# A change to a kernel

A Trainium2 kernel in Tile for eight cores. Each change is traced through the code before it is run; then its result is given, and at the end why.

## The inputs

From the reference program:

~~~python
D_MODEL = 1024
BATCH = 1
SEQ = 1024
DEPTH = 1
GRID_W = 64
CTX_LEN = 256
EPS = 1e-6
RG_WIDTH = D_MODEL
RG_BLOCKS = 16
RG_BLOCK = RG_WIDTH // RG_BLOCKS
RG_C = 8.0
CONV_W = 4
CONV_PAD_LEFT = 2
ML_WIDTH = D_MODEL
ML_HEADS = 4
ML_HEAD_DIM = ML_WIDTH // ML_HEADS
ML_QKV_BLOCK = 4
ML_CHUNK = 64
N_IN = 2 * RG_WIDTH + 2 * ML_WIDTH + 2 * D_MODEL
D_FF = int(math.ceil(8 * D_MODEL / 3 / 256)) * 256
kernel_name = "hybrid_rglru_mlstm_dit_block"
~~~

## The kernel

This version passes the check below. Parts that the changes do not touch are left out, as marked.

~~~python
from contextlib import ExitStack
import ml_dtypes
import numpy as np
import concourse.bass as bass
import concourse.tile as tile
from concourse import mybir
from concourse.libnrt import CoreAddress, get_dma_mask_from_physical, logical_to_physical_core_id
BF = mybir.dt.bfloat16
F32 = mybir.dt.float32
FR = mybir.dt.float32r
AF = mybir.ActivationFunctionType
ALU = mybir.AluOpType
AX = mybir.AxisListType
# ... lines 14 to 17 left out
EPS = 1e-6
# ... lines 19 to 45 left out
        before = p[:, None] < p[None, :]
# ... lines 47 to 57 left out
def kernel(tc, ins, outs):
    nc = tc.nc
    V, S, P, T, Y = nc.vector, nc.scalar, nc.gpsimd, nc.tensor, nc.sync
    pid = nc.partition_id()
# ... lines 62 to 69 left out
    with es:
        ps = es.enter_context(tc.psum_pool(name="ps", bufs=8))
        K = es.enter_context(tc.sbuf_pool(name="keep", bufs=1))
        es.enter_context(tc.manual_schedule(engines={ET.PE, ET.Activation, ET.DVE, ET.Pool}))
        A = es.enter_context(tc.sbuf_pool(name="arena", bufs=1))
        def bank(dt=F32, shape=None):
            return ps.tile(shape or [128, 512], dt, name="bank", tag="bank")
        def at(kb, shape, dt, name, bufs=None):
            return A.tile(shape, dt, name=name, offset=int(kb * 1024), bufs=bufs)
        def exchange(dst, src, stream, **pat):
            with tc.collective(replica_groups=GROUP, shared_outs=[dst], sems=1, stream=stream) as cc:
                (r,) = cc.sems
                inc = cc.remote_dma_broadcast_einops(dst, src, remote_sem=r, **pat)
                cc.wait_inc(r, inc, acquire=[dst])
        hp = pid // 2
        cst = K.tile([128, 288], BF, name="cst")
        S.dma_start(out=cst[:], in_=t_cs[:, :])
        identb, onesb, bmask = cst[:, 0:128], cst[:, 128:256], cst[:, 256:288]
# ... lines 88 to 91 left out
        vb = K.tile([128, 128], BF, name="vb")
        V.memset(vb[:], 0.0)
        rgw = at(41, [128, 2, 2, 128], BF, "rgw")
        V.memset(rgw[:], 0.0)
        epsf = K.tile([128, 1], F32, name="epsf")
        V.memset(epsf[:], EPS)
        ss = K.tile([128, 3], F32, name="ss")
        V.memset(ss[:], 1.0)
        onesf = K.tile([128, 128], F32, name="onesf")
# ... lines 101 to 106 stand in the diff
        xv = ins["x"][0].rearrange("(r c) e -> c r e", c=64)
        Y.dma_start(out=x_t[:], in_=xv[bass.ds(pid * 8, 8), :, :])
        wmA = at(24, [128, 8, 256], BF, "wmA")
        wmv = ins["w_mod"][0].rearrange("(k p) n -> p k n", p=128)
        Y.dma_start(out=wmA[:], in_=wmv[:, :, bass.ds(pid * 256, 256)])
        Y.dma_start(out=va[16:18, :], in_=ins["b_mod"][0, bass.ds(pid * 256, 256)].rearrange("(k p) -> k p", p=128))
        Y.dma_start(out=va[18:26, :], in_=ins["norm1_g"][0].rearrange("(k p) -> k p", p=128))
        xa = at(0, [128, 10, 1024], BF, "xa")
        win = ins["w_in"][0].rearrange("(k p) n -> p k n", p=128)
        w1 = at(28, [128, 8, 256], BF, "w1")
        identf = K.tile([128, 128], F32, name="identf")
        for s in range(10):
            if s == 2:
                Y.dma_start(out=identf[:], in_=t_ci[:, :])
            if s == 4:
                Y.dma_start(out=w1[:], in_=win[:, :, bass.ds(hp * 256 + 2048, 256)])
# ... lines 123 to 141 stand in the diff
                for b in range(2):
                    Y.dma_start(
# ... lines 144 to 146 left out
        for g, nm in enumerate(("rg_wa", "rg_wx")):
# ... lines 148 to 153 left out
        Y.dma_start(out=gbias[:, 0:1], in_=ins["ml_bi"][0, 0, :].partition_broadcast(128))
        Y.dma_start(out=gbias[:, 1:2], in_=ins["ml_bf"][0, 0, :].partition_broadcast(128))
        dcf = at(44, [128, 368], F32, "dcf")
        Y.dma_start(out=dcf[:], in_=t_cf[bass.ds(d * 128, 128), :])
        dcb = at(46, [128, 512], BF, "dcb")
        Y.dma_start(out=dcb[:], in_=t_cb[bass.ds(d * 128, 128), :])
        Y.dma_start(out=va2[0:4, :], in_=ins["b_mod"][0, bass.ds(pid * 512 + 2048, 512)].rearrange("(k p) -> k p", p=128))
        Y.dma_start(out=va2[4:12, :], in_=ins["norm2_g"][0].rearrange("(k p) -> k p", p=128))
        Y.dma_start(out=va2[12:20, :], in_=ins["final_norm_g"][:].rearrange("(k p) -> k p", p=128))
        ub = at(136, [128, 2, 1288], FR, "ub")
# ... lines 164 to 185 stand in the diff
                for k in range(8):
                    T.matmul(pm[:, 2 * j : 2 * j + 2], wt[:, k, j * 128 : (j + 1) * 128], sil[:, k, :], start=(k == 0), stop=(k == 7))
            V.tensor_tensor(
                dst.rearrange("p (j c) -> p j c", c=2),
                pm[:, 0 : 2 * nj].rearrange("p (j c) -> p j c", c=2),
                vA[:, brow : brow + nj].unsqueeze(2).to_broadcast([128, nj, 2]),
# ... lines 192 to 198 stand in the diff
                T.transpose(pt[:, k, :], xa[:, s, k * 128 : k * 128 + 128], identb)
            (V.tensor_copy if s % 2 else S.copy)(gat32[:, :, 128 * s : 128 * s + 128], pt[:])
        mods(wmA, 2, mmine[:, 0:4], 16)
# ... lines 202 to 211 stand in the diff
        V.tensor_copy(mvt[:], mall[:, :, 0:4])
        mv = mvt[:].rearrange("p r (i c) -> p (r i) c", c=2)
        g1n, g2n, gfn = vA[:, 18:26], vA[:, 36:44], vA[:, 44:52]
        s1 = K.tile([128, 8, 2], F32, name="s1")
        for c in range(2):
            V.scalar_tensor_tensor(s1[:, :, c], mv[:, 8:16, c], 1.0, g1n, op0=ALU.add, op1=ALU.mult)
        shb = K.tile([128, 8, 2], BF, name="shb")
        wl = at(116, [128, 8, 384], FR, "wl")
        wc = at(128, [128, 8, 256], FR, "wc")
        wcr = at(169.25, [128, 8, 128], FR, "wcr")
# ... lines 222 to 227 left out
        rsb = at(183.5, [128, 1280], F32, "rsb")
        for h in range(2):
            o = bank()
# ... lines 231 to 283 stand in the diff
                P.tensor_tensor(
                    bdn[:, q, b],
                    w4[:, q, b, :].unsqueeze(1).to_broadcast([128, 32, 4]),
# ... lines 287 to 291 left out
        for g in range(2):
            for b in range(2):
                for q in range(3):
                    P.tensor_scalar(
# ... lines 296 to 298 left out
                        None,
# ... lines 300 to 337 stand in the diff
            T.matmul(pg[:, 32 * b : 32 * b + 16], bdt[:, 2 + b, :], wgf[:, 1, b, :], start=False, stop=True)
            T.matmul(pg[:, 32 * b + 16 : 32 * b + 32], bdt[:, 4 + b, :], wgf[:, 2, b, :], start=True, stop=True)
        gxu = K.tile([128, 64], BF, name="gxu")
        V.tensor_copy(gxu[:], pg[:, 0:64])
        pqk = bank()
# ... lines 343 to 354 stand in the diff
            if len(sent) > 1:
                tc.add_manual_dep(
                    t.ins, sent[-2].ins.name, mybir.DependencyInfo(mybir.DependencyClass.Sync, mybir.DependencyReason.DATA), reason="at most two bulk pieces in flight"
                )
            sent.append(t)
        def mat(kb, nm, name):
            t = at(kb, [128, 8, 1024], BF, name)
            for h in range(4):
                bulk(t[:, 2 * h : 2 * h + 2], ins[nm][0].rearrange("(k p) n -> p k n", p=128)[:, 2 * h : 2 * h + 2])
            return t
# ... lines 365 to 374 left out
        def ffn_out(j):
            n = 4 if j < 5 else 2
            t = at(gofs[j], [128, n, 1024], BF, f"wfo{j}")
            for a in range(0, n, 2):
                r0 = 512 * j + 128 * a
# ... lines 380 to 428 stand in the diff
        pvl = bank(BF, [128, 128])
        T.transpose(pvl[:], va2[:], identb)
# ... lines 431 to 438 stand in the diff
                T.matmul(pb2[:, 2 * b : 2 * b + 2], w2[:, k, b, :], shb[:, k, :], start=(k == 0), stop=(k == 7))
        bias2 = K.tile([128, 4], F32, name="bias2")
# ... lines 441 to 516 stand in the diff
        gs = K.tile([128, 20], F32, name="gs")
        V.tensor_reduce(gs[:], gpa[:].rearrange("p r f -> p f r"), axis=AX.X, op=ALU.add)
# ... lines 519 to 523 left out
        S.activation(sp[:], sp[:], AF.Exp, scale=-1.0)
        S.activation(sp[:], sp[:], AF.Ln, bias=1.0)
        S.activation(kap[:], kap[:], AF.Ln, bias=1.0)
# ... lines 527 to 569 stand in the diff
        V.scalar_tensor_tensor(Gr[:, 1, :], Gr[:, 2, :], dcf[0:10, 367:368], Gr[:, 1, :], op0=ALU.add, op1=ALU.max)
# ... lines 571 to 576 stand in the diff
        V.tensor_copy(Ml[:], om[:, 0:10])
        mx = at(193.25, [128, 10, 10], F32, "mx")
        V.tensor_tensor(mx[:], pbm, Mend[:].unsqueeze(1).to_broadcast([128, 10, 10]), op=ALU.add)
# ... lines 580 to 585 stand in the diff
        V.tensor_tensor(Mt[:], Mp[:], Ml[:], op=ALU.max)
        nMt = K.tile([128, 10], F32, name="nMt")
        V.tensor_scalar(nMt[:], Mt[:], -1.0, None, op0=ALU.mult)
        D = K.tile([128, 4, 10], F32, name="D")
        V.tensor_tensor(D[:, 1], Gc[:], Mi[:], op=ALU.subtract)
        V.tensor_tensor(D[:, 0], Mp[:], Mt[:], op=ALU.subtract)
# ... lines 592 to 604 stand in the diff
                c = 2 + 4 * hh + n
                T.matmul(o[:, n * 128 : (n + 1) * 128], nMt[:, c : c + 1].to_broadcast([128, 128]), identf[:], start=False, stop=(n == 3))
# ... lines 607 to 612 stand in the diff
                for b in range(2):
                    T.matmul(
                        sc[:, n * 128 : (n + 1) * 128],
                        xc[:, b, 256 + c * 128 : 256 + (c + 1) * 128],
                        qt[:, b, c * 128 : (c + 1) * 128],
                        start=(b == 0),
                        stop=(b == 1),
                    )
            o = bank()
            for n in range(4):
                T.matmul(o[:, n * 128 : (n + 1) * 128], D[:, 0, 2 + 4 * hh + n : 3 + 4 * hh + n].to_broadcast([128, 128]), identf[:], start=True, stop=True)
# ... lines 624 to 657 stand in the diff
                        V.scalar_tensor_tensor(Cn[:, b, :], Cp[:, b, :], D[:, 3, bass.ds(n, 1)], o[:, 0:257], op0=ALU.mult, op1=ALU.add)
            if i >= 2:
                m = n - 2
                oi = bank()
# ... lines 662 to 680 stand in the diff
            hdd[0][:, 256:1280].rearrange("p (r s c) -> p s c r", s=8, c=8),
# ... lines 682 to 689 stand in the diff
            for hh in range(2):
                lat_proj(2 + g, hh)
        bal2 = at(189.5, [128, 8, 2, 128], BF, "bal2")
        exchange(bal2[:].rearrange("p r a t -> p r (a t)"), bun2[:].rearrange("p s a t -> p s (a t)"), "bundle2", rearrange="R p S f -> S p R f")
        for j in range(8):
            ffn_in(j)
# ... lines 696 to 700 left out
        gate1h = K.tile([128, 8], F32, name="gate1h")
# ... lines 702 to 704 left out
        V.tensor_tensor(hsum[:].rearrange("p h a n -> p h (a n)"), H[:, 0::2, :], H[:, 1::2, :], op=ALU.add)
        st = at(176.75, [128, 4, 6], F32, "st")
        ag = at(177.0, [128, 4, 2], F32, "ag")
# ... lines 708 to 713 stand in the diff
        V.reciprocal(hr[:], hr[:])
# ... lines 715 to 718 left out
        for h in range(2):
            o = bank(BF, [128, 4, 128])
            for m in range(4):
                mm = 4 * h + m
# ... lines 723 to 725 left out
        mix = at(136.0, [128, 8, 128], BF, "mix")
        mrg = at(138.0, [128, 8, 128], F32, "mrg")
        for h in range(2):
            o = bank()
            for m in range(4):
                mm = 4 * h + m
# ... lines 732 to 736 left out
        for h in range(2):
            o = bank()
            for m in range(4):
                mm = 4 * h + m
# ... lines 741 to 747 left out
        x1 = at(154.25, [128, 8, 128], F32, "x1")
        sqb = at(158.25, [128, 8, 128], BF, "sqb")
# ... lines 750 to 761 stand in the diff
        ffn_out(3)
# ... lines 763 to 811 left out
        for mm in range(8):
# ... lines 813 to 820 left out
        with tc.collective(replica_groups=GROUP, shared_outs=[oall[:]], sems=1, stream="out") as cc:
            (r,) = cc.sems
            for arm in tc.SwitchCoreId([ET.Pool]):
# ... lines 824 to 827 left out
                cc.remote_dma(oall[:, me, :], fin[:], remote_sem=r, pid=to.pnc, routing_id=to.rid, dma_engine_mask=masks[me])
                if me == 0:
                    cc.wait_inc(r, sum(bin(q).count("1") for q in masks), acquire=[oall[:]])
# ... lines 831 to 833 left out
~~~

## The check

Each version is built for the chip and then run in the instruction-level simulator with its race detector on. The run must end, and the outputs must be finite and agree with the reference within bounds. A version can fail by a data race, a semaphore race, a deadlock, NaN or inf, wrong values, a read of memory that it has not written, or a refusal by the build. The simulator fills memory that was never written with NaN and refuses most reads of bytes that still belong to an earlier tile. Tile gives a tile its slot at its first write; tiles of one tag take their slots in the order in which the code first writes them, while other ready work may be reordered; a deadlock over slots is found when the kernel is built. The race detector takes semaphore waits and drains, with what follows from them, as order. Queue order serves between TensorE's matmuls and transposes, except in the row-tile case below; on another engine it does not order a compute instruction's write after an earlier compute instruction's read, whatever the distance. It also counts as data races, when nothing orders them, two engines on one PSUM bank and 32-partition quadrant, reads included; two matmuls from different row tiles of one tiling mode into one bank and quadrant; and two Pool instructions in which different Q7 cores both read or both write the same 16 partitions, the cores being counted from each operand's start partition. A wait on an engine's compute instruction covers its earlier compute instructions. Most reads of SBUF or PSUM bytes last written under another tensor's name are refused, padding included.

## Change 1, to the kernel above

~~~diff
--- before.py
+++ after.py
@@ -101,6 +101,11 @@
         V.memset(onesf[:], 1.0)
         S.dma_start(out=va[0:8, :], in_=ins["c"][0].rearrange("(k p) -> k p", p=128))
         S.dma_start(out=va[8:16, :], in_=ins["c_ctx"][:].rearrange("(k p) -> k p", p=128))
+        S.dma_start(out=vb[0:4, :], in_=ins["rg_conv_w"][0])
+        for b in range(2):
+            S.dma_start(out=vb[4 + 4 * b : 8 + 4 * b, :], in_=ins["ml_conv_w"][0, :, bass.ds(hp * 256 + b * 128, 128)])
+        S.dma_start(out=vb[12:13, :], in_=ins["rg_conv_b"][:, :])
+        S.dma_start(out=vb[13:15, :], in_=ins["ml_conv_b"][0, bass.ds(hp * 256, 256)].rearrange("(b n) -> b n", b=2))
         dum = K.tile([128, 1], F32, name="dum")
         S.activation(dum[:], epsf[:], AF.Silu)
         x_t = at(175.25, [128, 1024], BF, "x_t")
@@ -123,19 +128,13 @@
             Y.dma_start(out=xa[:, s, :], in_=xv[8 * s : 8 * s + 8, :, :] if s < 8 else ins["ctx"][0, 128 * (s - 8) : 128 * (s - 7), :])
         w1r = at(156.25, [128, 8, 128], BF, "w1r")
         Y.dma_start(out=w1r[:], in_=win[:, :, bass.ds(pid * 128, 128)])
-        Y.dma_start(out=vb[19:21, :], in_=ins["rg_lambda"][0])
-        for b in range(2):
-            Y.dma_start(out=vb[4 + 4 * b : 8 + 4 * b, :], in_=ins["ml_conv_w"][0, :, bass.ds(hp * 256 + b * 128, 128)])
-        Y.dma_start(out=vb[13:15, :], in_=ins["ml_conv_b"][0, bass.ds(hp * 256, 256)].rearrange("(b n) -> b n", b=2))
-        Y.dma_start(out=vb[0:4, :], in_=ins["rg_conv_w"][0])
-        Y.dma_start(out=vb[12:13, :], in_=ins["rg_conv_b"][:, :])
-        Y.dma_start(out=vb[15:17, :], in_=ins["rg_ba"][0])
-        Y.dma_start(out=vb[17:19, :], in_=ins["rg_bx"][0])
-        Y.dma_start(out=vb[21:22, :], in_=ins["ml_norm_g"][:, :])
-        Y.dma_start(out=vb[22:23, :], in_=ins["ml_skip"][:, :])
+        for r0, nm in ((15, "rg_ba"), (17, "rg_bx"), (19, "rg_lambda")):
+            P.dma_start(out=vb[r0 : r0 + 2, :], in_=ins[nm][0])
+        P.dma_start(out=vb[21:22, :], in_=ins["ml_norm_g"][:, :])
+        P.dma_start(out=vb[22:23, :], in_=ins["ml_skip"][:, :])
         w4 = K.tile([128, 3, 2, 4], BF, name="w4")
         for q, nm in enumerate(("ml_wq", "ml_wk", "ml_wv")):
-            Y.dma_start(out=w4[:, q], in_=ins[nm][0, bass.ds(hp * 64, 64)].rearrange("(b n) i o -> (n i) b o", b=2))
+            P.dma_start(out=w4[:, q], in_=ins[nm][0, bass.ds(hp * 64, 64)].rearrange("(b n) i o -> (n i) b o", b=2))
         wgt = K.tile([128, 2, 2, 3, 2, 4], BF, name="wgt")
         for g, nm in enumerate(("ml_wi", "ml_wf")):
             for q in range(2):
@@ -164,22 +163,17 @@
         rb = at(188.5, [128, 1288], BF, "rb")
         z8 = K.tile([128, 8], F32, name="z8")
         P.memset(z8[:], 0.0)
-        for t in (ub[:, 0], ub[:, 1], rb[:]):
-            P.tensor_copy(t[:, 0:2], z8[:, 0:2])
-            P.tensor_copy(t[:, 1026:1029], z8[:, 0:3])
-            P.tensor_copy(t[:, 1285:1288], z8[:, 0:3])
         pv = bank(BF, [128, 128])
         T.transpose(pv[:], va[:], identb)
         junk = at(173.25, [128, 1024], BF, "junk")
-        V.scalar_tensor_tensor(junk[:], x_t[:], 1.0, x_t[:], op0=ALU.mult, op1=ALU.mult, accum_out=ss[:, 0:1])
+        V.scalar_tensor_tensor(junk[:], x_t[:], 1.0 / 1024, x_t[:], op0=ALU.mult, op1=ALU.mult, accum_out=ss[:, 0:1])
         vA = K.tile([128, 128], F32, name="vA")
         V.tensor_copy(vA[:, 0:26], pv[:, 0:26])
         sil = K.tile([128, 8, 2], BF, name="sil")
         S.activation(sil[:].rearrange("p k c -> p c k"), vA[:, 0:16].rearrange("p (c k) -> p c k", c=2), AF.Silu)
         mmine = K.tile([128, 5], F32, name="mmine")
         rs = mmine[:, 4:5]
-        S.activation(rs, ss[:, 0:1], AF.Sqrt, scale=1.0 / 1024, bias=epsf[:])
-        V.reciprocal(rs, rs)
+        P.tensor_scalar(rs, ss[:, 0:1], EPS, -0.5, op0=ALU.add, op1=ALU.pow)
         def mods(wt, nj, dst, brow):
             pm = bank()
             for j in range(nj):
@@ -192,7 +186,7 @@
                 op=ALU.add,
             )
         gat32 = at(48, [128, 8, 1280], FR, "gat32")
-        gat = at(88, [128, 8, 1280], BF, "gat")
+        gat = at(88, [128, 8, 1024], BF, "gat")
         def xtile(s):
             pt = bank(BF, [128, 8, 128])
             for k in range(8):
@@ -202,10 +196,10 @@
         mall = K.tile([128, 8, 5], F32, name="mall")
         exchange(mall[:], mmine[:], "mods", repeat="R p f -> S p R f")
         wmB = at(161.25, [128, 8, 512], BF, "wmB")
-        P.dma_start(out=wmB[:], in_=wmv[:, :, bass.ds(pid * 512 + 2048, 512)])
+        Y.dma_start(out=wmB[:], in_=wmv[:, :, bass.ds(pid * 512 + 2048, 512)])
         w2 = at(108, [128, 8, 4, 128], BF, "w2")
         for b, base in enumerate((1024, 3072, 4096, 5120)):
-            P.dma_start(out=w2[:, :, b, :], in_=win[:, :, bass.ds(pid * 128 + base, 128)])
+            Y.dma_start(out=w2[:, :, b, :], in_=win[:, :, bass.ds(pid * 128 + base, 128)])
         for s in range(6):
             xtile(s)
         mvt = K.tile([128, 8, 4], F32, name="mvt")
@@ -231,53 +225,69 @@
             for r_ in range(4):
                 T.matmul(o[:, r_ * 128 : (r_ + 1) * 128], mall[:, 4 * h + r_, 4:5].to_broadcast([128, 128]), identf[:], start=True, stop=True)
             S.copy(rsb[:, 512 * h : 512 * h + 512], o[:])
+        for k in range(8):
+            P.tensor_scalar(wc[:, k], w1[:, k], s1[:, k, 1:2], 0.0, op0=ALU.mult, op1=ALU.add)
         pb = bank()
         for b in range(2):
             for k in range(8):
                 T.matmul(pb[:, 2 * b : 2 * b + 2], w1[:, k, b * 128 : b * 128 + 128], shb[:, k, :], start=(k == 0), stop=(k == 7))
         bias = K.tile([128, 3, 2], F32, name="bias")
         V.tensor_copy(bias[:, 0:2], pb[:, 0:4].rearrange("p (j c) -> p j c", c=2))
+        def pads(t, bi):
+            for lo, hi, c in ((0, 2, 0), (1026, 1027, 0), (1027, 1029, 1), (1285, 1288, 1)):
+                P.tensor_scalar(t[:, lo:hi], z8[:, 0 : hi - lo], bi[:, c : c + 1], None, op0=ALU.subtract)
+        pads(ub[:, 0], bias[:, 0])
+        pads(ub[:, 1], bias[:, 1])
         def gat_scale(eng, k):
-            eng.tensor_tensor(gat[:, k, :], gat32[:, k, :], rsb[:], op=ALU.mult)
-        def evac(o, hh):
-            n = 256 if hh == 2 else 512
-            t = at(191.25, [128, 512], F32, "ev", bufs=2)
-            V.tensor_tensor(t[:, 0:n], o[:, 0:n], rsb[:, 512 * hh : 512 * hh + n], op=ALU.mult)
-            return t[:, 0:n]
+            eng.tensor_tensor(gat[:, k, :], gat32[:, k, 0:1024], rsb[:, 0:1024], op=ALU.mult)
         def proj(b, hh):
             n = 256 if hh == 2 else 512
             o = bank()
             for k in range(8):
                 w = wl[:, k, b * 128 : b * 128 + 128] if hh < 2 else wc[:, k, b * 128 : b * 128 + 128] if b < 2 else wcr[:, k, :]
                 T.matmul(o[:, 0:n], w, gat32[:, k, 512 * hh : 512 * hh + n], start=(k == 0), stop=(k == 7))
-            t = evac(o, hh)
-            bi = bias[:, b, (1 if hh == 2 else 0) : (2 if hh == 2 else 1)]
+            r_ = rsb[:, 512 * hh : 512 * hh + n]
             if hh == 2:
-                dst = ub[:, b, 1029:1285] if b < 2 else rb[:, 1029:1285]
-                S.activation(dst, t, AF.Identity, bias=bi)
+                V.tensor_tensor(ub[:, b, 1029:1285] if b < 2 else rb[:, 1029:1285], o[:, 0:n], r_, op=ALU.mult)
             elif b < 2:
-                S.activation(ub[:, b, 2 + 512 * hh : 2 + 512 * hh + 512], t, AF.Identity, bias=bi)
+                V.tensor_tensor(ub[:, b, 2 + 512 * hh : 2 + 512 * hh + 512], o[:], r_, op=ALU.mult)
             else:
                 dst = rb[:, 2:1026].rearrange("p (r c) -> p c r", c=64)[:, 32 * hh : 32 * hh + 32, :]
-                S.activation(dst, t.rearrange("p (c r) -> p c r", r=16), AF.Identity, bias=bi)
+                V.tensor_tensor(dst, o[:].rearrange("p (c r) -> p c r", r=16), r_.rearrange("p (c r) -> p c r", r=16), op=ALU.mult)
         proj(0, 0)
         for s in range(6, 8):
             xtile(s)
         proj(1, 0)
+        proj(0, 1)
         for s in range(8, 10):
             xtile(s)
-        for k in range(8):
-            S.activation(wc[:, k], w1[:, k], AF.Copy, scale=s1[:, k, 1:2])
         for s in range(8, 10):
-            V.scalar_tensor_tensor(junk[:], xa[:, s, :], 1.0, xa[:, s, :], op0=ALU.mult, op1=ALU.mult, accum_out=ss[:, s - 7 : s - 6])
+            S.activation(junk[:], xa[:, s, :], AF.Square, scale=1.0 / 32, accum_out=ss[:, s - 7 : s - 6])
         rsc = K.tile([128, 2], F32, name="rsc")
-        S.activation(rsc[:], ss[:, 1:3], AF.Sqrt, scale=1.0 / 1024, bias=epsf[:])
-        V.reciprocal(rsc[:], rsc[:])
+        P.tensor_scalar(rsc[:], ss[:, 1:3], EPS, -0.5, op0=ALU.add, op1=ALU.pow)
+        proj(1, 1)
         pvb = bank(BF, [128, 128])
         T.transpose(pvb[:], vb[:], identb)
         vB = K.tile([128, 128], F32, name="vB")
         V.tensor_copy(vB[:], pvb[:])
         rgcb, mlcb = vB[:, 12:13], vB[:, 13:15]
+        cdm = at(32, [128, 2, 4, 128], FR, "cdm")
+        for b in range(2):
+            for j in range(4):
+                V.tensor_scalar(cdm[:, b, j, :], identb, vB[:, 4 + 4 * b + j : 5 + 4 * b + j], None, op0=ALU.mult)
+        pb = bank()
+        for k in range(8):
+            T.matmul(pb[:, 0:2], w1r[:, k, :], shb[:, k, :], start=(k == 0), stop=(k == 7))
+        V.tensor_copy(bias[:, 2], pb[:, 0:2])
+        o = bank()
+        for r_ in range(2):
+            T.matmul(o[:, r_ * 128 : (r_ + 1) * 128], rsc[:, r_ : r_ + 1].to_broadcast([128, 128]), identf[:], start=True, stop=True)
+        S.copy(rsb[:, 1024:1280], o[:, 0:256])
+        wsum = K.tile([128, 3], F32, name="wsum")
+        V.tensor_reduce(wsum[:], vB[:, 0:12].rearrange("p (q j) -> p q j", j=4), axis=AX.X, op=ALU.add)
+        cbias = K.tile([128, 3, 2], F32, name="cbias")
+        for b in range(3):
+            V.tensor_scalar(cbias[:, b], bias[:, b], wsum[:, (1 + b) % 3 : (1 + b) % 3 + 1], mlcb[:, b : b + 1] if b < 2 else rgcb, op0=ALU.mult, op1=ALU.add)
         bdn = at(37, [128, 3, 2, 32, 4], BF, "bdn")
         for q in range(3):
             for b in range(2):
@@ -300,38 +310,57 @@
                         op0=ALU.mult,
                     )
         wgf = wgo[:].rearrange("p q b h d g -> p q b (h d g)")
+        for k in range(8):
+            P.tensor_scalar(wl[:, k, 256:384], w1r[:, k], s1[:, k, 0:1], 0.0, op0=ALU.mult, op1=ALU.add)
+        for k in range(8):
+            P.tensor_scalar(wcr[:, k], w1r[:, k], s1[:, k, 1:2], 0.0, op0=ALU.mult, op1=ALU.add)
+        pads(rb, bias[:, 2])
         cdr = at(36, [128, 4, 128], BF, "cdr")
         for j in range(4):
-            P.tensor_scalar(cdr[:, j, :], identb, vB[:, j : j + 1], None, op0=ALU.mult)
+            P.tensor_scalar(cdr[:, j, :], identb, vB[:, j : j + 1], 0.0, op0=ALU.mult, op1=ALU.add)
         xT = K.tile([128, 8, 128], BF, name="xT")
         P.tensor_copy(xT[:], gat32[:, :, bass.ds(pid * 128, 128)])
-        proj(0, 1)
-        cdm = at(32, [128, 2, 4, 128], FR, "cdm")
+        proj(0, 2)
+        proj(1, 2)
+        def conv(buf, i, seg):
+            o = bank()
+            base, n = (1027, 256) if seg == 2 else (512 * seg, 512)
+            for j in range(4):
+                T.matmul(o[:, 0:n], cdr[:, j, :] if i == 0 else cdm[:, i - 1, j, :], buf[:, base + j : base + j + n], start=(j == 0), stop=(j == 3))
+            return o, n
+        segpos = {0: 256, 1: 768, 2: 0}
+        xc = at(146.25, [128, 2, 1280], FR, "xc")
+        xcb = at(156.25, [128, 2, 1280], BF, "xcb")
+        ubb = at(26, [128, 2, 1288], BF, "ubb")
+        def mlconv(b, seg):
+            o, n = conv(ub[:, b], 1 + b, seg)
+            p0 = segpos[seg]
+            S.activation(xc[:, b, p0 : p0 + n], o[:, 0:n], AF.Silu, bias=cbias[:, b, (1 if seg == 2 else 0) : (2 if seg == 2 else 1)])
+            V.tensor_copy(xcb[:, b, p0 : p0 + n], xc[:, b, p0 : p0 + n])
+        def upos(c):
+            return 1029 + 128 * c if c < 2 else 2 + 128 * (c - 2)
+        def gate_half(part):
+            pgt = bank()
+            for c in range(10):
+                for b in range(2):
+                    src = xcb[:, b, c * 128 : (c + 1) * 128] if part == 0 else ubb[:, b, upos(c) : upos(c) + 128]
+                    T.matmul(pgt[:, c * 16 : c * 16 + 16], src, gxu[:, 32 * b + 16 * part : 32 * b + 16 * part + 16], start=(b == 0), stop=(b == 1))
+            return pgt[:, 0:160].rearrange("p (c s g) -> p s c g", s=8, g=2)
         for b in range(2):
-            for j in range(4):
-                V.tensor_scalar(cdm[:, b, j, :], identb, vB[:, 4 + 4 * b + j : 5 + 4 * b + j], None, op0=ALU.mult)
-        o = bank()
-        for r_ in range(2):
-            T.matmul(o[:, r_ * 128 : (r_ + 1) * 128], rsc[:, r_ : r_ + 1].to_broadcast([128, 128]), identf[:], start=True, stop=True)
-        S.copy(rsb[:, 1024:1280], o[:, 0:256])
-        for k in range(6):
-            gat_scale(P, k)
-        S.activation(dum[:], epsf[:], AF.Silu)
-        proj(0, 2)
+            V.tensor_scalar(ubb[:, b, 2:1026], ub[:, b, 2:1026], bias[:, b, 0:1], None, op0=ALU.add)
+        for b in range(2):
+            mlconv(b, 0)
+            mlconv(b, 1)
+        for b in range(2):
+            V.tensor_scalar(ubb[:, b, 1029:1285], ub[:, b, 1029:1285], bias[:, b, 1:2], None, op0=ALU.add)
         pbt = bank(BF, [128, 6, 128])
         for q in range(3):
             for b in range(2):
                 T.transpose(pbt[:, 2 * q + b, :], bd[q][b], identb)
         bdt = at(38.5, [128, 6, 128], BF, "bdt")
-        V.tensor_copy(bdt[:], pbt[:])
-        proj(1, 1)
-        pb = bank()
-        for k in range(8):
-            T.matmul(pb[:, 0:2], w1r[:, k, :], shb[:, k, :], start=(k == 0), stop=(k == 7))
-        V.tensor_copy(bias[:, 2], pb[:, 0:2])
-        for k in range(8):
-            V.tensor_scalar(wl[:, k, 256:384], w1r[:, k], s1[:, k, 0:1], None, op0=ALU.mult)
-        proj(1, 2)
+        S.copy(bdt[:], pbt[:])
+        for b in range(2):
+            mlconv(b, 2)
         pg = bank()
         for b in range(2):
             T.matmul(pg[:, 32 * b : 32 * b + 16], bdt[:, b, :], wgf[:, 0, b, :], start=True, stop=False)
@@ -343,12 +372,14 @@
         for b in range(2):
             T.matmul(pqk[:, b * 128 : (b + 1) * 128], bdt[:, b, :], bdt[:, 2 + b, :], start=True, stop=True)
         mqk = at(40, [128, 2, 128], FR, "mqk")
-        V.tensor_scalar(mqk[:], pqk[:, 0:256].rearrange("p (b n) -> p b n", b=2), 1.0 / 16, None, op0=ALU.mult)
-        ubb = at(26, [128, 2, 1288], BF, "ubb")
-        V.tensor_copy(ubb[:, 0], ub[:, 0])
-        V.tensor_copy(ubb[:, 1], ub[:, 1])
-        for k in range(8):
-            V.tensor_scalar(wcr[:, k], w1r[:, k], s1[:, k, 1:2], None, op0=ALU.mult)
+        S.activation(mqk[:], pqk[:, 0:256].rearrange("p (b n) -> p b n", b=2), AF.Copy, scale=1.0 / 16)
+        gpu = K.tile([128, 8, 10, 2], F32, name="gpu")
+        V.tensor_copy(gpu[:], gate_half(1))
+        gpm = K.tile([128, 8, 10, 2], F32, name="gpm")
+        V.tensor_tensor(gpm[:], gate_half(0), gpu[:], op=ALU.add)
+        gpa = K.tile([128, 8, 20], F32, name="gpa")
+        exchange(gpa[:], gpm[:].rearrange("p s c g -> p s (c g)"), "gates", rearrange="R p S f -> S p R f")
+        proj(2, 0)
         sent = []
         def bulk(out, in_):
             t = Y.dma_start(out=out, in_=in_)
@@ -380,49 +411,12 @@
                 bulk(t[:, a : a + 2, :], ins["w_ffn_out"][0, r0 : r0 + 256, :].rearrange("(a p) n -> p a n", p=128))
             wfo[j] = t
         wbr = mat(0, "w_branch_rg", "wbr")
-        def conv(buf, i, seg):
-            o = bank()
-            base, n = (1027, 256) if seg == 2 else (512 * seg, 512)
-            for j in range(4):
-                T.matmul(o[:, 0:n], cdr[:, j, :] if i == 0 else cdm[:, i - 1, j, :], buf[:, base + j : base + j + n], start=(j == 0), stop=(j == 3))
-            return o, n
-        segpos = {0: 256, 1: 768, 2: 0}
-        xc = at(146.25, [128, 2, 1280], FR, "xc")
-        xcb = at(156.25, [128, 2, 1280], BF, "xcb")
-        def mlconv(b):
-            for seg in (2, 0, 1):
-                o, n = conv(ub[:, b], 1 + b, seg)
-                p0 = segpos[seg]
-                S.activation(xc[:, b, p0 : p0 + n], o[:, 0:n], AF.Silu, bias=mlcb[:, b : b + 1])
-        def upos(c):
-            return 1029 + 128 * c if c < 2 else 2 + 128 * (c - 2)
-        def gate_half(part):
-            pgt = bank()
-            for c in range(10):
-                for b in range(2):
-                    src = xcb[:, b, c * 128 : (c + 1) * 128] if part == 0 else ubb[:, b, upos(c) : upos(c) + 128]
-                    T.matmul(pgt[:, c * 16 : c * 16 + 16], src, gxu[:, 32 * b + 16 * part : 32 * b + 16 * part + 16], start=(b == 0), stop=(b == 1))
-            return pgt[:, 0:160].rearrange("p (c s g) -> p s c g", s=8, g=2)
-        mlconv(0)
-        mlconv(1)
-        for b in range(2):
-            for p0, n in ((0, 256), (256, 512), (768, 512)):
-                V.tensor_copy(xcb[:, b, p0 : p0 + n], xc[:, b, p0 : p0 + n])
-        gpu = K.tile([128, 8, 10, 2], F32, name="gpu")
-        V.tensor_copy(gpu[:], gate_half(1))
-        proj(2, 0)
-        gpm = K.tile([128, 8, 10, 2], F32, name="gpm")
-        V.tensor_tensor(gpm[:], gate_half(0), gpu[:], op=ALU.add)
-        gpa = K.tile([128, 8, 20], F32, name="gpa")
-        exchange(gpa[:], gpm[:].rearrange("p s c g -> p s (c g)"), "gates", rearrange="R p S f -> S p R f")
         hb = K.tile([128, 4], F32, name="hb")
         V.tensor_scalar(hb[:], vB[:, 15:19], 0.5, None, op0=ALU.mult)
         ngh = K.tile([128, 2], F32, name="ngh")
         V.tensor_scalar(ngh[:], vB[:, 21:23], 0.5, None, op0=ALU.mult)
         gbf = K.tile([128, 2], F32, name="gbf")
         V.tensor_copy(gbf[:], gbias[:])
-        for k in (6, 7):
-            gat_scale(V, k)
         S.activation(dum[:], epsf[:], AF.Exp)
         kap = K.tile([128, 2], F32, name="kap")
         S.activation(kap[:], vB[:, 19:21], AF.Exp, scale=-1.0)
@@ -431,8 +425,6 @@
         V.tensor_copy(vA[:, 32:52], pvl[:, 0:20])
         mmB = K.tile([128, 8], F32, name="mmB")
         mods(wmB, 4, mmB[:], 32)
-        mallB = K.tile([128, 8, 8], F32, name="mallB")
-        exchange(mallB[:], mmB[:], "modsB", repeat="R p f -> S p R f")
         pb2 = bank()
         for b in range(4):
             for k in range(8):
@@ -441,76 +433,32 @@
         V.tensor_copy(bias2[:], pb2[:, 0:8:2])
         halfb = K.tile([128, 4], F32, name="halfb")
         V.tensor_scalar(halfb[:], bias2[:], 0.5, None, op0=ALU.mult)
-        big = at(48, [128, 8, 1280], F32, "big")
-        thr = [big[:, 0, :], big[:, 2, :]]
-        thi = [big[:, 1, :], big[:, 3, :]]
-        ta = [big[:, 4, :], big[:, 5, :]]
-        aa = [big[:, 6, :], big[:, 7, :]]
-        hdd = ta
+        for k in range(8):
+            V.tensor_scalar(w2[:, k], w2[:, k], s1[:, k, 0:1], None, op0=ALU.mult)
+        w2s = w2
         qt = at(161.25, [128, 2, 1024], FR, "qt")
         vx = at(173.25, [128, 10, 257], BF, "vx")
         P.memset(vx[:, :, 256:257], 1.0)
         xs = at(130.5, [128, 1024], BF, "xs")
-        P.tensor_scalar(xs[:], xcb[:].rearrange("p b t -> p (b t)")[:, bass.ds(d * 1280 + 256, 1024)], ngh[:, 1:2], None, op0=ALU.mult)
         kw = at(178.4375, [128, 10, 256], BF, "kw")
         def do_qt(b, hh):
             o = bank()
             T.matmul(o[:], mqk[:, b, :], xc[:, b, 256 + 512 * hh : 768 + 512 * hh], start=True, stop=True)
             V.tensor_copy(qt[:, b, 512 * hh : 512 * hh + 512], o[:])
-        def do_vx(cc):
+        def do_v(cc):
             o = bank()
             for c2 in range(2):
                 c = 2 * cc + c2
                 for b in range(2):
                     T.matmul(o[:, c2 * 256 + b * 128 : c2 * 256 + b * 128 + 128], ubb[:, b, upos(c) : upos(c) + 128], bd[2][b], start=True, stop=True)
-            V.tensor_copy(vx[:, 2 * cc : 2 * cc + 2, 0:256], o[:].rearrange("p (c n) -> p c n", c=2))
+            S.copy(vx[:, 2 * cc : 2 * cc + 2, 0:256], o[:].rearrange("p (c n) -> p c n", c=2))
+        def do_k(cc):
             o = bank(BF, [128, 2, 2, 128])
             for c2 in range(2):
                 c = 2 * cc + c2
                 for b in range(2):
                     T.transpose(o[:, c2, b, :], xcb[:, b, c * 128 : (c + 1) * 128], identb)
             V.tensor_copy(kw[:, 2 * cc : 2 * cc + 2, :], o[:].rearrange("p c b n -> p c (b n)"))
-        def rg_tanh(dd):
-            for g in range(2):
-                for p0, n in ((0, 256), (256, 512), (768, 512)):
-                    o = bank()
-                    T.matmul(o[:, 0:n], rgw[:, dd, g, :], xrb[:, p0 : p0 + n], start=True, stop=True)
-                    S.activation((thr, thi)[g][dd][:, p0 : p0 + n], o[:, 0:n], AF.Tanh, scale=0.5, bias=hb[:, 2 * g + dd : 2 * g + dd + 1])
-            V.scalar_tensor_tensor(thi[dd], thi[dd], 1.0, xrb[:], op0=ALU.add, op1=ALU.mult)
-        def rg1(dd):
-            S.activation(ta[dd], thr[dd], AF.Tanh, scale=kap[:, dd : dd + 1], bias=kap[:, dd : dd + 1])
-            S.activation(aa[dd], thr[dd], AF.Exp, scale=nkap[:, dd : dd + 1], bias=nkap[:, dd : dd + 1])
-            S.activation(thr[dd], thr[dd], AF.Exp, scale=nkap2[:, dd : dd + 1], bias=nkap2[:, dd : dd + 1])
-            V.scalar_tensor_tensor(thr[dd], thr[dd], 1.0, ta[dd], op0=ALU.add, op1=ALU.mult)
-        def rg2(dd):
-            S.activation(ta[dd], thr[dd], AF.Sqrt, scale=0.25)
-            P.tensor_tensor(thi[dd], thi[dd], ta[dd], op=ALU.mult)
-        def rg3(dd):
-            hd, a_, b_ = hdd[dd], aa[dd], thi[dd]
-            if dd == 0:
-                V.tensor_tensor_scan(hd, a_, b_, 0.0, op0=ALU.mult, op1=ALU.add)
-            else:
-                V.tensor_tensor_scan(hd[:, 255::-1], a_[:, 255::-1], b_[:, 255::-1], 0.0, op0=ALU.mult, op1=ALU.add)
-                V.tensor_tensor_scan(hd[:, 1279:255:-1], a_[:, 1279:255:-1], b_[:, 1279:255:-1], hd[:, 0:1], op0=ALU.mult, op1=ALU.add)
-        for b in range(2):
-            for hh in range(2):
-                do_qt(b, hh)
-        bun = at(136, [128, 8, 3, 128], BF, "bun")
-        bun2 = at(142, [128, 8, 2, 128], BF, "bun2")
-        DST = ((bun, 2), (bun, 0), (bun2, 0), (bun2, 1))
-        w2s = w2
-        def lat_proj(b, hh):
-            o = bank()
-            for k in range(8):
-                T.matmul(o[:], w2s[:, k, b, :], gat[:, k, 512 * hh : 512 * hh + 512], start=(k == 0), stop=(k == 7))
-            t, q = DST[b]
-            S.activation(
-                t[:, 4 * hh : 4 * hh + 4, q, :],
-                o[:].rearrange("p (s t) -> p s t", s=4),
-                AF.Tanh if b else AF.Gelu_apprx_tanh,
-                scale=0.5 if b else 1.0,
-                bias=halfb[:, b : b + 1] if b else bias2[:, 0:1],
-            )
         tri = dcf[:, 0:128]
         pbm = dcf[:, 256:356].rearrange("p (a b) -> p a b", a=10)
         bef = dcf[0:10, 356:366]
@@ -527,43 +475,39 @@
         S.activation(dum[:], epsf[:], AF.Exp)
         li = K.tile([128, 10], F32, name="li")
         V.tensor_scalar(li[:], gv[:, :, 0], gbf[:, 0:1], None, op0=ALU.add)
-        for k in range(8):
-            V.tensor_scalar(w2s[:, k], w2[:, k], s1[:, k, 0:1], None, op0=ALU.mult)
         proj(2, 1)
-        proj(2, 2)
+        do_qt(0, 0)
         lf = K.tile([128, 10], F32, name="lf")
         V.scalar_tensor_tensor(lf[:], fx[:], 0.0, sp[:], op0=ALU.min, op1=ALU.subtract)
-        nkap = K.tile([128, 2], F32, name="nkap")
-        V.tensor_scalar(nkap[:], kap[:], -4.0, None, op0=ALU.mult)
-        nkap2 = K.tile([128, 2], F32, name="nkap2")
-        V.tensor_scalar(nkap2[:], kap[:], -8.0, None, op0=ALU.mult)
-        V.tensor_scalar(kap[:], kap[:], 4.0, None, op0=ALU.mult)
         o = bank()
         T.matmul(o[0:10, 0:128], lf[:], onesf[:], start=True, stop=True)
+        do_v(0)
+        proj(2, 2)
         totb = K.tile([10, 128], F32, name="totb")
         V.tensor_copy(totb[:], o[0:10, 0:128])
-        do_vx(0)
         o2 = bank()
         T.matmul(o2[:, 0:10], tri, lf[:], start=True, stop=False)
         T.matmul(o2[:, 0:10], totb[:], bef, start=False, stop=True)
-        xrb = at(132.5, [128, 1280], BF, "xrb")
-        for seg in (2, 0, 1):
-            o, n = conv(rb[:], 0, seg)
-            p0 = segpos[seg]
-            S.activation(xrb[:, p0 : p0 + n], o[:, 0:n], AF.Identity, bias=rgcb)
+        do_k(0)
         Bc = K.tile([128, 10], F32, name="Bc")
         V.tensor_copy(Bc[:], o2[:, 0:10])
         Gc = K.tile([128, 10], F32, name="Gc")
         V.tensor_tensor(Gc[:], li[:], Bc[:], op=ALU.subtract)
         o = bank()
         T.transpose(o[0:10, 0:128], Gc[:], identf[:])
-        do_vx(1)
         Gr = at(191.25, [10, 3, 128], F32, "Gr")
         zr = at(192.75, [10, 128], F32, "zr")
         P.memset(zr[:], 0.0)
+        do_qt(1, 0)
         V.tensor_copy(Gr[:, 0, :], o[0:10, 0:128])
         gmx = K.tile([10, 1], F32, name="gmx")
         V.tensor_reduce(gmx[:], Gr[:, 0, :], axis=AX.X, op=ALU.max)
+        xrb = at(132.5, [128, 1280], BF, "xrb")
+        def rgconv(seg):
+            o, n = conv(rb[:], 0, seg)
+            p0 = segpos[seg]
+            S.activation(xrb[:, p0 : p0 + n], o[:, 0:n], AF.Identity, bias=cbias[:, 2, (1 if seg == 2 else 0) : (2 if seg == 2 else 1)])
+        rgconv(0)
         V.tensor_tensor_scan(Gr[:, 1, :], zr[:], Gr[:, 0, :], NEG, op0=ALU.add, op1=ALU.max)
         V.tensor_tensor_scan(Gr[:, 2, ::-1], zr[:], Gr[:, 0, ::-1], NEG, op0=ALU.add, op1=ALU.max)
         V.tensor_scalar(Gr[:, 1, :], Gr[:, 1, :], dcf[0:10, 366:367], None, op0=ALU.add)
@@ -571,6 +515,7 @@
         om = bank()
         T.matmul(om[:, 16:26], gmx[:].to_broadcast([10, 128]), identf[0:10, 0:10], start=True, stop=True)
         T.transpose(om[:, 0:10], Gr[:, 1, :], identf[0:10, 0:10])
+        rgconv(2)
         Ml = K.tile([128, 10], F32, name="Ml")
         Mend = K.tile([128, 10], F32, name="Mend")
         V.tensor_copy(Mend[:], om[:, 16:26])
@@ -580,6 +525,7 @@
         Mp = K.tile([128, 10], F32, name="Mp")
         V.tensor_reduce(Mp[:], mx[:], axis=AX.X, op=ALU.max)
         V.tensor_scalar(Mp[:], Mp[:], 0.0, None, op0=ALU.max)
+        do_v(1)
         Mi = K.tile([128, 10], F32, name="Mi")
         V.tensor_tensor(Mi[:], Mp[:], Mend[:], op=ALU.max)
         Mt = K.tile([128, 10], F32, name="Mt")
@@ -592,13 +538,15 @@
         V.tensor_tensor(D[:, 2], nMt[:], Bc[:], op=ALU.subtract)
         V.tensor_tensor(D[:, 3], Mp[:], Mi[:], op=ALU.subtract)
         S.activation(D[:], D[:], AF.Exp)
-        rg_tanh(0)
-        for cc in (2, 3, 4):
-            do_vx(cc)
+        rgconv(1)
+        do_qt(0, 1)
+        do_qt(1, 1)
+        for c in range(2):
+            V.tensor_scalar(kw[:, c, :], kw[:, c, :], D[:, 1, c : c + 1], None, op0=ALU.mult)
         qtb = at(169.25, [128, 2, 1024], BF, "qtb")
         W = at(124, [128, 8, 128], BF, "W")
         PT = W
-        def weights_half(hh):
+        for hh in range(2):
             o = bank()
             T.matmul(o[:], identb, dcb[:], start=True, stop=False)
             for n in range(4):
@@ -607,6 +555,15 @@
             for n in range(4):
                 c = 2 + 4 * hh + n
                 S.activation(W[:, 4 * hh + n, :], o[:, n * 128 : (n + 1) * 128], AF.Exp, bias=Gc[:, c : c + 1])
+        for cc in (2, 3, 4):
+            do_v(cc)
+            do_k(cc)
+        do_k(1)
+        for c in (2, 9):
+            V.tensor_scalar(kw[:, c, :], kw[:, c, :], D[:, 1, c : c + 1], None, op0=ALU.mult)
+        for c in (3, 8, 4, 7, 5, 6):
+            P.tensor_scalar(kw[:, c, :], kw[:, c, :], D[:, 1, c : c + 1], 0.0, op0=ALU.mult, op1=ALU.add)
+        for hh in range(2):
             sc = bank()
             for n in range(4):
                 c = 4 * hh + n
@@ -624,34 +581,94 @@
             for b in range(2):
                 V.tensor_tensor(qtb[:, b, 512 * hh : 512 * hh + 512], qt[:, b, 512 * hh : 512 * hh + 512], o[:], op=ALU.mult)
             V.tensor_tensor(PT[:, 4 * hh : 4 * hh + 4, :].rearrange("p n t -> p (n t)"), sc[:], W[:, 4 * hh : 4 * hh + 4, :].rearrange("p n t -> p (n t)"), op=ALU.mult)
-        for c in (0, 1, 2, 9, 3, 8, 4, 7, 5, 6):
-            V.tensor_scalar(kw[:, c, :], kw[:, c, :], D[:, 1, c : c + 1], None, op0=ALU.mult)
-        weights_half(0)
-        rg_tanh(1)
-        weights_half(1)
-        rg1(0)
-        rg1(1)
-        lat_proj(1, 0)
+        mallB = K.tile([128, 8, 8], F32, name="mallB")
+        exchange(mallB[:], mmB[:], "modsB", repeat="R p f -> S p R f")
+        nkap = K.tile([128, 2], F32, name="nkap")
+        V.tensor_scalar(nkap[:], kap[:], -4.0, None, op0=ALU.mult)
+        V.tensor_scalar(kap[:], kap[:], 4.0, None, op0=ALU.mult)
+        for k in range(8):
+            gat_scale(P if k < 5 else V, k)
+        big = at(48, [128, 8, 1280], F32, "big")
+        thr = [big[:, 0, :], big[:, 2, :]]
+        thi = [big[:, 1, :], big[:, 3, :]]
+        ta = [big[:, 4, :], big[:, 5, :]]
+        aa = [big[:, 6, :], big[:, 7, :]]
+        hdd = ta
+        def rg_tanh(dd):
+            for g in (1, 0):
+                for p0, n in ((0, 256), (256, 512), (768, 512)):
+                    o = bank()
+                    T.matmul(o[:, 0:n], rgw[:, dd, g, :], xrb[:, p0 : p0 + n], start=True, stop=True)
+                    S.activation((thr, thi)[g][dd][:, p0 : p0 + n], o[:, 0:n], AF.Tanh, scale=0.5, bias=hb[:, 2 * g + dd : 2 * g + dd + 1])
+        def rg_x(dd):
+            V.scalar_tensor_tensor(thi[dd], thi[dd], 1.0, xrb[:], op0=ALU.add, op1=ALU.mult)
+        def rg_exp(dd):
+            S.activation(aa[dd], thr[dd], AF.Exp, scale=nkap[:, dd : dd + 1], bias=nkap[:, dd : dd + 1])
+            S.activation(ta[dd], thr[dd], AF.Tanh, scale=kap[:, dd : dd + 1], bias=kap[:, dd : dd + 1])
+            P.tensor_tensor(thr[dd], aa[dd], aa[dd], op=ALU.mult)
+        def rg_sq(dd):
+            V.scalar_tensor_tensor(thr[dd], thr[dd], 1.0, ta[dd], op0=ALU.add, op1=ALU.mult)
+        def rg_sqrt(dd):
+            S.activation(ta[dd], thr[dd], AF.Sqrt, scale=0.25)
+        def rg_b(dd, eng):
+            eng.tensor_tensor(thi[dd], thi[dd], ta[dd], op=ALU.mult)
+        def rg_scan(dd):
+            hd, a_, b_ = hdd[dd], aa[dd], thi[dd]
+            if dd == 0:
+                V.tensor_tensor_scan(hd, a_, b_, 0.0, op0=ALU.mult, op1=ALU.add)
+            else:
+                V.tensor_tensor_scan(hd[:, 255::-1], a_[:, 255::-1], b_[:, 255::-1], 0.0, op0=ALU.mult, op1=ALU.add)
+                V.tensor_tensor_scan(hd[:, 1279:255:-1], a_[:, 1279:255:-1], b_[:, 1279:255:-1], hd[:, 0:1], op0=ALU.mult, op1=ALU.add)
+        bun = at(136, [128, 8, 3, 128], BF, "bun")
+        bun2 = at(142, [128, 8, 2, 128], BF, "bun2")
+        DST = ((bun, 2), (bun, 0), (bun2, 0), (bun2, 1))
+        def lat_proj(b, hh):
+            o = bank()
+            for k in range(8):
+                T.matmul(o[:], w2s[:, k, b, :], gat[:, k, 512 * hh : 512 * hh + 512], start=(k == 0), stop=(k == 7))
+            t, q = DST[b]
+            def evac():
+                S.activation(
+                    t[:, 4 * hh : 4 * hh + 4, q, :],
+                    o[:].rearrange("p (s t) -> p s t", s=4),
+                    AF.Tanh if b else AF.Gelu_apprx_tanh,
+                    scale=0.5 if b else 1.0,
+                    bias=halfb[:, b : b + 1] if b else bias2[:, 0:1],
+                )
+            return evac
         hO = at(120, [128, 8 * 256], BF, "hO")
         Cs = [at(126 + 1.0625 * i, [128, 2, 257], BF, f"C{i}") for i in range(2)]
         kwf = kw[:].rearrange("p c n -> p (c n)")
         vxf = vx[:].rearrange("p c n -> p (c n)")
         PTf = PT[:].rearrange("p c n -> p (c n)")
+        def chunk(i):
+            return i + d * (1 - 2 * i) if i < 2 else i + d * (11 - 2 * i)
+        kv = {}
+        def do_kv(i):
+            n = chunk(i)
+            kv[i] = [bank(), bank()]
+            for b in range(2):
+                T.matmul(kv[i][b][:, 0:257], kwf[:, bass.ds(n * 256 + b * 128, 128)], vxf[:, bass.ds(n * 257, 257)], start=True, stop=True)
+        ev = []
         extra = {
-            1: lambda: lat_proj(1, 1),
-            2: lambda: rg2(0),
-            3: lambda: lat_proj(0, 0),
-            5: lambda: (lat_proj(0, 1), rg3(0)),
-            6: lambda: rg2(1),
-            8: lambda: rg3(1),
+            1: lambda: (rg_tanh(0),),
+            2: lambda: (rg_x(0),),
+            3: lambda: (rg_exp(0),),
+            4: lambda: (rg_tanh(1),),
+            5: lambda: (rg_sq(0), rg_exp(1)),
+            6: lambda: (rg_x(1),),
+            7: lambda: (ev.append(lat_proj(0, 0)), lat_proj(1, 0)()),
+            8: lambda: (ev.append(lat_proj(0, 1)), lat_proj(1, 1)()),
         }
+        do_kv(0)
         for i in range(10):
-            n = i + d * (1 - 2 * i) if i < 2 else i + d * (11 - 2 * i)
+            n = chunk(i)
             Cp, Cn = Cs[(i + 1) % 2], Cs[i % 2]
+            if i + 1 < 9:
+                do_kv(i + 1)
             if i < 9:
                 for b in range(2):
-                    o = bank()
-                    T.matmul(o[:, 0:257], kwf[:, bass.ds(n * 256 + b * 128, 128)], vxf[:, bass.ds(n * 257, 257)], start=True, stop=True)
+                    o = kv[i][b]
                     if i == 0:
                         V.tensor_copy(Cn[:, b, :], o[:, 0:257])
                     else:
@@ -662,19 +679,30 @@
                 T.matmul(oi[:, 0:257], PTf[:, bass.ds(m * 128, 128)], vxf[:, bass.ds(n * 257, 257)], start=True, stop=False)
                 for b in range(2):
                     T.matmul(oi[:, 0:257], qtb[:, b, bass.ds(m * 128, 128)], Cp[:, b, :], start=False, stop=(b == 1))
+                hraw = at(183.5, [128, 257], F32, "hraw", bufs=4)
+                S.copy(hraw[:], oi[:, 0:257])
                 dn = K.tile([128, 1], F32, name="dn", bufs=2)
-                V.scalar_tensor_tensor(dn[:], oi[:, 256:257], -1.0, D[:, 2, bass.ds(n, 1)], op0=ALU.mult, op1=ALU.max)
-                V.tensor_tensor(dn[:], dn[:], oi[:, 256:257], op=ALU.max)
-                V.reciprocal(dn[:], dn[:])
-                S.activation(hO[:, bass.ds(m * 256, 256)], oi[:, 0:256], AF.Copy, scale=dn[:])
+                P.tensor_scalar(dn[:], hraw[:, 256:257], D[:, 2, bass.ds(n, 1)], None, op0=ALU.abs_max)
+                P.tensor_scalar(hO[:, bass.ds(m * 256, 256)], hraw[:, 0:256], dn[:], None, op0=ALU.divide)
             if i in extra:
                 extra[i]()
-        wbm = mat(16, "w_branch_ml", "wbm")
-        wo = mat(32, "w_out", "wo")
+        H = at(116, [128, 8, 256], BF, "H")
+        exchange(H[:], hO[:].rearrange("p (s f) -> p s f", s=8), "h", rearrange="R p S f -> S p R f")
+        P.tensor_scalar(xs[:], xcb[:].rearrange("p b t -> p (b t)")[:, bass.ds(d * 1280 + 256, 1024)], ngh[:, 1:2], 0.0, op0=ALU.mult, op1=ALU.add)
+        rg_sq(1)
+        for dd in range(2):
+            rg_sqrt(dd)
+        for f in ev:
+            f()
         V.scalar_tensor_tensor(
             bun[:, :, 1, :], bun[:, :, 0, :], 1.0, xs[:].rearrange("p (s t) -> p s t", s=8), op0=ALU.add, op1=ALU.mult
         )
         V.tensor_scalar(bun[:, :, 0, :], bun[:, :, 0, :], 1.0, ngh[:, 0:1], op0=ALU.add, op1=ALU.mult)
+        for dd in range(2):
+            rg_b(dd, V)
+            rg_scan(dd)
+        wbm = mat(16, "w_branch_ml", "wbm")
+        wo = mat(32, "w_out", "wo")
         V.tensor_tensor(hdd[0][:, 256:1280], hdd[0][:, 256:1280], hdd[1][:, 256:1280], op=ALU.add)
         V.tensor_tensor(
             bun[:, :, 2, :].rearrange("p s (c r) -> p s c r", r=16),
@@ -682,8 +710,6 @@
             bun[:, :, 2, :].rearrange("p s (c r) -> p s c r", r=16),
             op=ALU.mult,
         )
-        H = at(116, [128, 8, 256], BF, "H")
-        exchange(H[:], hO[:].rearrange("p (s f) -> p s f", s=8), "h", rearrange="R p S f -> S p R f")
         bal = at(183.5, [128, 8, 3, 128], BF, "bal")
         exchange(bal[:].rearrange("p r a t -> p r (a t)"), bun[:].rearrange("p s a t -> p s (a t)"), "bundle", rearrange="R p S f -> S p R f")
         for g in range(2):
@@ -708,6 +734,7 @@
         hf = hsum[:].rearrange("p h a n -> p h (a n)")
         for h in range(4):
             V.bn_stats(st[:, h, :], hf[:, h, :])
+        for h in range(4):
             V.bn_aggr(ag[:, h, :], st[:, h, :])
         hr = at(177.25, [128, 4], F32, "hr")
         S.activation(hr[:], ag[:, :, 1], AF.Sqrt, bias=epsf[:])
@@ -750,12 +777,10 @@
         osum = bank()
         for mm in range(9):
             if mm < 8:
-                h, m = divmod(mm, 4)
-                if m == 0:
-                    o = bank()
+                o = bank()
                 for k in range(8):
-                    T.matmul(o[:, m * 128 : (m + 1) * 128], wo[:, k, mm * 128 : (mm + 1) * 128], mix[:, k, :], start=(k == 0), stop=(k == 7))
-                V.scalar_tensor_tensor(x1[:, mm, :], o[:, m * 128 : (m + 1) * 128], gate1h[:, mm : mm + 1], xT[:, mm, :], op0=ALU.mult, op1=ALU.add)
+                    T.matmul(o[:, 0:128], wo[:, k, mm * 128 : (mm + 1) * 128], mix[:, k, :], start=(k == 0), stop=(k == 7))
+                V.scalar_tensor_tensor(x1[:, mm, :], o[:, 0:128], gate1h[:, mm : mm + 1], xT[:, mm, :], op0=ALU.mult, op1=ALU.add)
                 S.activation(sqb[:, mm, :], x1[:, mm, :], AF.Square)
             if mm > 0:
                 T.matmul(osum[:, 0:128], onesb, sqb[:, mm - 1, :], start=(mm == 1), stop=(mm == 8))
~~~

### Trace

1. Hunks in order.
 - 101/123: `vb` rows and `w4` move from `Y` to `S` and `P` DMAs.
 - 164: old zero pads removed; `x_t` squares scaled 1/1024; `rs` by `P` add/pow.
 - 192: `gat` shrinks to 8×1024 BF.
 - 202: `wmB`, `w2` loads move to `Y`.
 - 231: `wc` on `P`; `pads`; `evac` and its tile `ev` removed; `proj` writes without bias; `cdm`, `bias[:, 2]`, context `rsb` earlier; `wsum`, `cbias` new.
 - 300/343: `wl`, `wcr`, `pads(rb, …)` on `P`; conv, `ubb`, gates earlier.
 - 380–527: old definitions removed; `do_vx` split into `do_v`, `do_k`; `rgconv` split.
 - 571–624: `kw` scaling on `V` and `P`; `modsB` exchange, `gat_scale`, `big` later; `lat_proj` now returns `evac`; `do_kv` new.
 - 662/682: `hraw` (bufs=4), `dn`, `hO` by `P`; "h" exchange earlier; `ev` calls after the loop.
 - 708/750: `bn_aggr` loop split; one bank per `mm`.

2. `vb`: `V.memset(vb[:], 0.0)` stands before the new DMAs. Rows are 0:4, 4:8, 8:12, 12, 13:15, then on `P` 15:17, 17:19, 19:21, 21, 22. They are disjoint and give the same set as before. `T.transpose(pvb[:], vb[:], identb)` follows, so nothing read there is unwritten.

3. Norms: `ss[:, 0:1]` becomes sum(x²/1024), and `Square` with scale 1/32 gives the same form in `ss[:, 1:3]` (s=8 writes 1:2, s=9 writes 2:3). Adding EPS and raising to -0.5 matches the removed square root and reciprocal. All operands are in SBUF, so the Trainium skill's PSUM page, which denies GpSimd any PSUM operand, is respected.

4. Pads: do values and coverage still agree? Columns 0:2 and 1026:1027 get -bias[0]; 1027:1029 and 1285:1288 get -bias[1]. Data occupies 2:1026 and 1029:1285. Conv of raw data plus bias·sum(w) then sees u+bias inside and 0 at the pads. Segment 1 reads up to 512+3+511=1026; segment 2 reads 1027 to 1285. `wsum` indices for b=0,1,2 are 1,2,0, against rows 4:8, 8:12, 0:4. Consistent. `ubb` pads are unwritten, but `upos(c)` spans only 1029:1285 and 2:1026.

5. Arena: `gat` is 16 KiB, 88 to 104, clear of `w2` at 108. `big` spans 48 to 88 over `gat32`; its first write, in `rg_tanh(0)` at i=1, follows `gat_scale` and `proj(2, 2)`. `W` at 124 overlies `wl` (116 to 128), whose last read is in `proj(2, 1)`, before it. `hraw` is 4×1028 bytes, 4112 before padding, over `rsb` (5120 bytes from 183.5); `rsb` was last read in `gat_scale`. `xs` at 130.5 overlies `wc`, finished at `proj(1, 2)`.

6. Banks: `do_kv(0)` takes two banks and i=0 takes two more for `kv[1]`. At i=1, `kv[2]` is written before `V` reads `kv[1]`, then `rg_tanh(0)` uses six banks one after another, each drained by `S`. A middle trip, i=5: `kv[6]`, one `oi`, no bank in `extra`. At i=7, `kv[8]` plus a held `lat_proj(0, 0)` bank; at i=8 no new kv pair (9 < 9 is false) and a second held bank. Could the held banks starve `T`? At most a few of eight are held, and `for f in ev: f()` drains them on `S` after `rg_sqrt`, which waits on `V` and `P` work but on no later matmul. No cycle shows.

7. `dn`: `abs_max` of `hraw[:, 256:257]` with `D[:, 2]`, an Exp result and so positive, equals the removed max(-x, D, x). `divide` by `dn` replaces reciprocal and scale. `P` reads SBUF copies only, all from partition 0.

8. `lat_proj`: who calls the closure it now returns? The new body ends `return evac`; the `S.activation` into `t[:, 4 * hh : 4 * hh + 4, q, :]` sits inside `def evac():`. Calls:
 - i=7: `ev.append(lat_proj(0, 0)), lat_proj(1, 0)()`.
 - i=8: `ev.append(lat_proj(0, 1)), lat_proj(1, 1)()`.
 - After `exchange(bal…)`, hunk 682 ends at `for g in range(2):`, and the unchanged lines below it are `for hh in range(2):` and `lat_proj(2 + g, hh)`, with no trailing `()`.
 The next hunk begins at line 708, so those lines stand as printed. For g=0, hh=0 the eight matmuls run with `w2s[:, k, 2, :]`, and the returned function is dropped; the same for (2,1), (3,0), (3,1).

9. What do those four calls write? `DST = ((bun, 2), (bun, 0), (bun2, 0), (bun2, 1))`. b=2 and b=3 are the only writers of `bun2`, planes 0 and 1. With the closures dropped, `bun2` has no write at all. `bun` is unaffected: b=0 via `ev`, b=1 called directly, plane 1 by `V`.

10. Reader: `exchange(bal2[:]…, bun2[:]…, "bundle2", …)` sends all of `bun2`. `bun2` is 8·2·128·2 = 4096 bytes, 142 to 146 KiB. `ub` at 136 KiB is 2·1288·4 = 10304 bytes, ending at 146.0625, so it covers that whole range and was written by `proj` and `pads`. The DMA source therefore holds bytes last written under `ub`'s name, and no write gave `bun2` its slot.

11. Remaining: `bn_aggr` in its own loop follows all `bn_stats`. The last loop takes a bank per `mm`, each read by `V` before reuse, with `osum` held besides. Nothing of note there.

12. Ranking: the missing evacuation of `bun2` is certain on every schedule and on every core; no other place gave a definite fault. Wrong values would be the consequence if stale bytes were let through, but the check refuses such a read before any comparison. The build might object to a tile read without a write, which is the same fault met sooner. Forecast: the version should fail at the "bundle2" exchange, by reading `bun2`, which was never written and still lies on `ub`'s bytes.

Verdict before the run: it reads memory that it has not written, or goes out of bounds (chance of passing: 3 in 100).

### Result

The version was refused by the build.

~~~text
AssertionError: tensor_scalar on nc.gpsimd: op0=add and op1=pow must each be one of bypass, add, subtract, mult, max, min, is_equal, is_gt, is_ge, is_le, is_lt, the Pool engine's TENSOR_SCALAR op set (neuron-cc: NCC_IXCG966 "Instruction engine check failed (Pool)"; a bit-vector op pair is a Vector-engine-only form there, NCC_IBIR766). not_equal and the bit-vector ops run on nc.vector.tensor_scalar; divide, pow, mod and abs_max on neither engine's tensor_scalar
~~~

## Trying a fix

The message refuses `add` with `pow` on Pool. The change set it off by replacing square root and reciprocal with `P.tensor_scalar(rs, ..., EPS, -0.5, ...)`; the `rsc` line repeats it. By the message's last sentence, Vector's `tensor_scalar` takes no `pow` either, so moving the lines is no cure. `dn` uses `abs_max` and `hO` uses `divide`, also refused. A repair must supply 1/sqrt(mean + EPS) from the already scaled `ss`, so the old 1/1024 stays out, and max(-x, D, x), a reciprocal and a scale. Behind this refusal stands the fault of steps 8 to 10: `lat_proj(2 + g, hh)` drops its closure, leaving `bun2` unwritten; trailing `()` calls it.

~~~diff
--- before.py
+++ after.py
@@ -174,5 +174,6 @@
         mmine = K.tile([128, 5], F32, name="mmine")
         rs = mmine[:, 4:5]
-        P.tensor_scalar(rs, ss[:, 0:1], EPS, -0.5, op0=ALU.add, op1=ALU.pow)
+        S.activation(rs, ss[:, 0:1], AF.Sqrt, bias=epsf[:])
+        V.reciprocal(rs, rs)
         def mods(wt, nj, dst, brow):
             pm = bank()
@@ -265,5 +266,6 @@
             S.activation(junk[:], xa[:, s, :], AF.Square, scale=1.0 / 32, accum_out=ss[:, s - 7 : s - 6])
         rsc = K.tile([128, 2], F32, name="rsc")
-        P.tensor_scalar(rsc[:], ss[:, 1:3], EPS, -0.5, op0=ALU.add, op1=ALU.pow)
+        S.activation(rsc[:], ss[:, 1:3], AF.Sqrt, bias=epsf[:])
+        V.reciprocal(rsc[:], rsc[:])
         proj(1, 1)
         pvb = bank(BF, [128, 128])
@@ -683,6 +685,8 @@
                 S.copy(hraw[:], oi[:, 0:257])
                 dn = K.tile([128, 1], F32, name="dn", bufs=2)
-                P.tensor_scalar(dn[:], hraw[:, 256:257], D[:, 2, bass.ds(n, 1)], None, op0=ALU.abs_max)
-                P.tensor_scalar(hO[:, bass.ds(m * 256, 256)], hraw[:, 0:256], dn[:], None, op0=ALU.divide)
+                V.scalar_tensor_tensor(dn[:], hraw[:, 256:257], -1.0, D[:, 2, bass.ds(n, 1)], op0=ALU.mult, op1=ALU.max)
+                V.tensor_tensor(dn[:], dn[:], hraw[:, 256:257], op=ALU.max)
+                V.reciprocal(dn[:], dn[:])
+                P.tensor_scalar(hO[:, bass.ds(m * 256, 256)], hraw[:, 0:256], dn[:], 0.0, op0=ALU.mult, op1=ALU.add)
             if i in extra:
                 extra[i]()
@@ -715,5 +719,5 @@
         for g in range(2):
             for hh in range(2):
-                lat_proj(2 + g, hh)
+                lat_proj(2 + g, hh)()
         bal2 = at(189.5, [128, 8, 2, 128], BF, "bal2")
         exchange(bal2[:].rearrange("p r a t -> p r (a t)"), bun2[:].rearrange("p s a t -> p s (a t)"), "bundle2", rearrange="R p S f -> S p R f")
~~~

No printed Pool `tensor_scalar` then uses an operation outside the listed set, and all four closures that write `bun2` run. No tile or bank is added. The new risk is `V` waiting in the loop for the `S` copy into `hraw`; that copy waits only for matmuls already issued, so no cycle of banks follows. The many reordered parts of the change have not yet been run and could still hide a race, which keeps the chance moderate. Chance of passing: 66 in 100.

The patched version passed the check.

The run confirms that the build accepts these lines and that the whole passes; it was not run on a chip, and no hunk was tested alone. The patch cures the fault, but gives up Pool for both roots and for `dn`, whose max steps could stay there. The forecast's "waits only for matmuls already issued" is false: with `bufs=4` the copy into `hraw` also waits for earlier readers of its slot.

## Why change 1 failed

The deciding rule comes from the message: an engine's `tensor_scalar` takes only the ops of its own set, wherever the operands lie. Before the change `S.activation` took the root, `V.reciprocal` inverted, and `V` formed the maximum, so no such op stood on Pool. The second fault's rule is that `lat_proj` writes nothing into `bun` or `bun2` until the function it returns is called.

On a chip. The build refuses this version, so no program exists and nothing reaches a chip.

The trace in hindsight. Step 3 passed over the fault: it weighed the algebra and the memory of the new norm lines, and never asked whether Pool's `tensor_scalar` has the op. Step 7 did likewise for `dn` and `hO`. The printed code gave a warning, not proof: the change put ops on `P` that no other printed `P.tensor_scalar` uses. The message prints the op list.

Steps 8 to 10 found a second, real defect, which the patched version mends with the trailing `()`; how it would have failed was not run. Step 12 ranked it first because the build's check of ops was left out, and its "no other place gave a definite fault" is false.

To carry over. When a change moves arithmetic to the Pool engine's `tensor_scalar`, check each op against that engine's op set (`pow`, `divide` and `abs_max` are refused there, and by the message on the Vector engine's `tensor_scalar` too) before checking algebra and memory.
